# A change to a kernel

A Trainium2 kernel in Tile for eight cores. Each change is traced through the code before it is run; then its result is given, and at the end why.

## The inputs

From the reference program:

~~~python
D_MODEL = 1024
BATCH = 1
SEQ = 256
DEPTH = 2
CHUNK = 64
D_MIX = D_MODEL
D_POOL = D_MIX // 2
POOL_WINDOWS = (2, 4, 8, 16)
N_POOL_GROUPS = len(POOL_WINDOWS)
POOL_GROUP = D_POOL // N_POOL_GROUPS
D_MLSTM = D_MIX - D_POOL
N_MLSTM_HEADS = 4
MLSTM_HEAD_DIM = D_MLSTM // N_MLSTM_HEADS
CONV_WIDTH = 4
D_IN = D_POOL + 4 * D_MLSTM + 2 * N_MLSTM_HEADS
D_FF_DENSE = ((8 * D_MODEL // 3 + 127) // 128) * 128
N_EXPERTS = 8
TOP_K = 2
D_FF_EXPERT = 7 * D_MODEL // 2
N_DENSE_LAYERS = (DEPTH + 1) // 2
N_MOE_LAYERS = DEPTH // 2
ALPHA = (2 * DEPTH) ** 0.25
BETA = (8 * DEPTH) ** -0.25
LN_EPS = 1e-5
kernel_name = "hybrid_pool_mlstm_moe_deepnorm"
~~~

The reference program's inputs, by name, type and shape, before any split over the cores:

~~~text
x: bfloat16 [1, 256, 1024]
w_in: bfloat16 [2, 1024, 2568]
b_gates: bfloat16 [2, 8]
conv_w: bfloat16 [2, 4, 1024]
conv_b: bfloat16 [2, 1024]
pool_w: bfloat16 [2, 4, 128, 128]
pool_scale: bfloat16 [2, 512]
mlstm_g: bfloat16 [2, 512]
w_out: bfloat16 [2, 1024, 1024]
ln1_g: bfloat16 [2, 1024]
ln1_b: bfloat16 [2, 1024]
ln2_g: bfloat16 [2, 1024]
ln2_b: bfloat16 [2, 1024]
wg_dense: bfloat16 [1, 1024, 2816]
wu_dense: bfloat16 [1, 1024, 2816]
wd_dense: bfloat16 [1, 2816, 1024]
w_router: bfloat16 [1, 1024, 8]
b_router: bfloat16 [1, 8]
wg_exp: bfloat16 [1, 8, 1024, 3584]
wu_exp: bfloat16 [1, 8, 1024, 3584]
wd_exp: bfloat16 [1, 8, 3584, 1024]
~~~

## The kernel

This version passes the check below. Parts that the changes do not touch are left out, as marked.

~~~python
from concourse import mybir
import concourse.bass as bass
AF = mybir.ActivationFunctionType
ALU = mybir.AluOpType
AX = mybir.AxisListType
bf = mybir.dt.bfloat16
f32 = mybir.dt.float32
i32 = mybir.dt.int32
M8 = ("core_a", "core_b", "hbm")
ALPHA = 4.0 ** 0.25
EPS = 1e-5
LNEXP = "natural_log_exp_and_others"
GROUPS = [list(range(8))]
PUMPS = (0, 2, 14, 4, 21, 0, 5)
def input_shard_spec():
    return {
        "w_out": (None, None, M8),
        "wg_dense": (None, None, M8),
        "wu_dense": (None, None, M8),
        "wd_dense": (None, M8, None),
        "wg_exp": (None, None, None, "hbm"),
        "wu_exp": (None, None, None, "hbm"),
        "wd_exp": (None, None, "hbm", None),
    }
def kernel(tc, ins, outs):
    nc = tc.nc
    out = outs[0]
    V, S, G, T, SP = nc.vector, nc.scalar, nc.gpsimd, nc.tensor, nc.sync
    pid = nc.partition_id()
    hh = pid // 2
    pp = pid % 2
    NOSYNC = mybir.DependencyInfo(mybir.DependencyClass.NoSync, mybir.DependencyReason.DATA)
    SYNC = mybir.DependencyInfo(mybir.DependencyClass.Sync, mybir.DependencyReason.DATA)
    import contextlib
    es = contextlib.ExitStack()
    with es:
        cp = es.enter_context(tc.sbuf_pool(name="const", bufs=1))
        wp = es.enter_context(tc.sbuf_pool(name="wts", bufs=1))
        ap_ = es.enter_context(tc.sbuf_pool(name="act", bufs=1))
        tp = es.enter_context(tc.sbuf_pool(name="tmp", bufs=1))
        def ctile(shape, dt, name):
            return cp.tile(shape, dt, name=name)
        def act4(shape, dt, name):
            return ap_.tile(shape, dt, name=name, tag="act4", bufs=5)
        def tmp(shape, dt, name, tag=None, bufs=1):
            return tp.tile(shape, dt, name=name, tag=tag or name, bufs=bufs)
        queue, later, gates, free = [], [], [], []
        def load(dst, src):
            i = SP.dma_start(out=dst, in_=src)
            depth = 6 if len(queue) < 9 or free else (3 if len(queue) < 24 else 4)
            if len(queue) >= depth:
                tc.add_manual_dep(i.ins, queue[-depth].ins.name, SYNC, reason="throttle")
            for g in gates:
                tc.add_manual_dep(i.ins, g.ins.name, SYNC, reason="exchange first")
            gates.clear()
            queue.append(i)
            return i
        def pump(n, gate=None):
            for _ in range(min(n, len(later))):
                load(*later.pop(0)())
            if gate is not None:
                gates.append(gate)
# ... lines 63 to 67 left out
        def load_gw(l):
            load(gw[:, l], ins["w_in"][l].rearrange("(k p) f -> p k f", p=128)[:, :, 2560:2568])
        load_gw(0)
        E0 = wp.tile([128, 8, 512], bf, name="E0", tag="s0")
        E1 = wp.tile([128, 8, 512], bf, name="E1", tag="s1")
        E2 = wp.tile([128, 4, 8, 128], bf, name="E2", tag="e2")
        def win(l, col):
            return ins["w_in"][l].rearrange("(k p) f -> p k f", p=128)[:, :, bass.ds(hh * 128 + col, 128)]
        def load_win(l, E):
            load(E[:, :, 0:128], win(l, 512))
            load(E[:, :, 128:256], win(l, 1024))
            load(E[:, :, 256:384], win(l, 1536))
            load(E2[:, l], win(l, 0))
            load(E[:, :, 384:512], win(l, 2048))
        load_win(0, E0)
        def load_wout(l):
            load(E2[:, 2 + l], ins["w_out"][l].rearrange("(k p) f -> p k f", p=128))
# ... lines 85 to 89 left out
        S.dma_start(out=parC[0:64], in_=ins["conv_w"][:, :, :].rearrange("l j (c p) -> (l j c) p", p=128))
        S.dma_start(out=parC[64:80], in_=ins["conv_b"][:, :].rearrange("l (c p) -> (l c) p", p=128))
        S.dma_start(out=parC[80:88], in_=ins["pool_scale"][:, :].rearrange("l (c p) -> (l c) p", p=128))
        S.dma_start(out=parC[88:96], in_=ins["mlstm_g"][:, :].rearrange("l (c p) -> (l c) p", p=128))
        S.dma_start(out=bgraw[:], in_=ins["b_gates"][:, :].flatten().partition_broadcast(128))
        es.enter_context(tc.manual_schedule(engines={mybir.EngineType.PE}))
        ps = es.enter_context(contextlib.ExitStack())
        pA = ps.enter_context(tc.psum_pool(name="psA", bufs=1))
        def bank(shape, dt, name):
            return pA.tile(shape, dt, name=name, tag="b", bufs=7)
        def warm(n, t=None):
            if n:
                t = t if t is not None else pA.tile([128, 512], f32, name="wm", tag="f", bufs=1)
                for _ in range(n):
                    T.matmul(t[:], zerob[:, 0:128], zerob[:], start=True, stop=True)
        ident = ctile([128, 128], f32, "ident")
        identb = ctile([128, 128], bf, "identb")
# ... lines 107 to 109 left out
        epsc = ctile([128, 1], f32, "epsc")
        zerob = ctile([128, 512], bf, "zerob")
        dif = ctile([128, 384], f32, "dif")
# ... lines 113 to 130 left out
        def sel_gates(l):
            V.tensor_copy(gsel[:, l].rearrange("p k (t o) -> p k t o", o=1), gw[:, l].rearrange("p k (t c) -> p k t c", c=4)[:, :, :, bass.ds(hh, 1)])
        def make_diag(l):
            for qk in range(2):
                for j in range(4):
                    V.tensor_scalar(diag[:, l, qk, j], identb[:], cw(l, j, qk), None, ALU.mult)
        ET = mybir.EngineType
        with tc.manual_schedule(engines={ET.PE, ET.DVE, ET.Pool}):
# ... lines 139 to 186 left out
        V.tensor_tensor(out=band[:], in0=bt[:], in1=xd[:], op=ALU.subtract)
        def seq_mm(items):
            n = len(items)
            for i, (o, l, r, st) in enumerate(items):
                T.matmul(o, l, r, start=st, stop=i == n - 1, skip_group_check=True)
        stc = ctile([128, 2, 2, 33], bf, "stc")
        G.memset(stc[:], 0.0)
        def exchange(rs, rb, nm, cc, sems, dst, S4):
            rq = tmp([128, 256], bf, "rq" + nm, "rqb")
            S.activation(rq[:], rb[:], AF.Square)
# ... lines 197 to 204 left out
            cc.remote_dma_broadcast_einops(S4[:], s4[:], remote_sem=sems[1], repeat="R p t -> S p R t")
            cc.wait_inc(sems[0], 16, acquire=[dst[:]])
            cc.wait_inc(sems[1], 16, acquire=[S4[:]])
        def open_block(outs_, n):
            blk = contextlib.ExitStack()
            cc = blk.enter_context(tc.collective(replica_groups=GROUPS, shared_outs=[o[:] for o in outs_], sems=n))
            return blk, cc
# ... lines 212 to 237 left out
        def gbcols(i, l, nm):
            t = tmp([128, 8, 33], bf, "gb" + nm, "gb")
            V.memset(t[:], 0.0)
            for z in range(2):
                V.tensor_copy(t[:, :, 32 * z:32 * z + 1], par[:, (i + z) * 16 + l * 8:(i + z) * 16 + l * 8 + 8].rearrange("p (k o) -> p k o", o=1))
            return t
        def fold(W, n, gb, sc, col):
            pf = pA.tile([33, 512], f32, name="pf", tag="f", bufs=1)
            for k in range(8):
                T.matmul(pf[:, 0:n], gb[:, k], W[:, k], start=k == 0, stop=k == 7)
            V.tensor_copy(sc[:, col:col + n], pf[:, 0:n])
        def own_norm(rown, rstd, mr, i, l, nm):
            pmr = bank([128, 256], f32, "pmr" + nm)
            for b in range(2):
                T.matmul(pmr[:, b * 128:(b + 1) * 128], mr[:, b:b + 1].to_broadcast([128, 128]), ident[:], start=b == 0, stop=b == 1, skip_group_check=True)
            h = tmp([128, 256], f32, "hown" + nm, "hown", 1)
            V.tensor_tensor(out=h[:], in0=rown[:], in1=rstd[:], op=ALU.mult)
            V.tensor_tensor(out=h[:], in0=h[:], in1=pmr[:], op=ALU.subtract)
            V.tensor_scalar(h[:], h[:], hgb[:, i * 2 + l: i * 2 + l + 1], hgb[:, (i + 1) * 2 + l:(i + 1) * 2 + l + 1], ALU.mult, ALU.add)
            return h
        def mixer(l, XT, E, ln, fill, mid=None, gap=None, pumps=(0, 0)):
            U = E2[:, l]
# ... lines 260 to 391 left out
            mrow = tmp([1, 128], f32, "mrow")
            V.tensor_copy(mrow[:], mrep[0:1, bass.ds(pp * 128, 128)])
            T.matmul(psM[:], mrow[:], ones[0:1, 0:1], start=True, stop=True)
            em = tmp([128, 1], f32, "em")
            V.tensor_tensor(out=em[:], in0=psM[:], in1=bcol[:, bass.ds(pp, 1)], op=ALU.add)
            V.tensor_scalar(em[:], em[:], -40.0, None, ALU.max)
            S.activation(em[:], em[:], AF.Exp, scale=-2.0)
            kq = tmp([128, 384], bf, "kq")
            cb = lambda z: hsel[:, 16 + 2 * l + z:17 + 2 * l + z]
            V.scalar_tensor_tensor(kq[:, 0:256], psC[:, 1], cb(1), sg[:, 0:256], ALU.add, ALU.mult)
            V.scalar_tensor_tensor(kq[:, 256:384], psC[:, 0, own], cb(0), sg[:, 256:384], ALU.add, ALU.mult)
            psS = bank([128, 2, 128], f32, "psS")
            for i in range(2):
# ... lines 405 to 418 left out
            V.tensor_copy(dsq[:], psN[:, 128:129])
            V.tensor_scalar(dsq[:], dsq[:], dsq[:, 0:1], em[:, 0:1], ALU.mult, ALU.max)
            V.tensor_scalar(dn[:], dsq[:], EPS, mv[:, 1:2], ALU.mult, ALU.add)
            V.tensor_scalar(dn[:], dn[:], 1e-37, None, ALU.max)
            S.activation(dn[:], dn[:], AF.Ln)
            S.activation(dn[:], dn[:], AF.Exp, scale=-0.5)
            hn = tmp([128, 128], f32, "hnm")
            V.scalar_tensor_tensor(hn[:], psN[:, 0:128], mv[:, 0:1], so[:], ALU.subtract, ALU.mult)
            yb = tmp([128, 128], bf, "yb")
            V.tensor_scalar(yb[:], hn[:], dn[:, 0:1], None, ALU.mult)
            blks.append(opener())
            psY = bank([128, 128], bf, "psY")
            T.transpose(psY[:], yb[:], identb[:])
            ysl = V.tensor_scalar(ys[:, 1], psY[:], hsel[:, 22 + l:23 + l], None, ALU.mult)
            pump(pumps[0], ysl)
            blk, cc = blks.pop()
            yg = ygs[l]
            cc.remote_dma_broadcast_einops(yg[:], ys[:], remote_sem=cc.sems[0], repeat="R p j t -> S p R j t")
            cc.wait_inc(cc.sems[0], 16, acquire=[yg[:]])
            pump(pumps[1])
            fv = fill() if ln is None else fill(rstd, mr_)
            pX = bank([128, 256], f32, "pX")
            n = 0
            for j in range(2):
                for h in range(4):
                    T.matmul(pX[:].rearrange("p (a t) -> p a t", a=2), E2[:, 2 + l, j * 4 + h], yg[:, 2 * h:2 * h + 2, j], start=n == 0, stop=n == 7)
                    n += 1
            return blk, cc, pX, ((rstd, mr_, fv) if ln is not None else fv)
        xown = tmp([128, 256], f32, "xown")
        xg = tmp([128, 256], f32, "xg")
        V.tensor_copy(xown[:].rearrange("p (o t) -> p o t", o=1), xT[:, bass.ds(pid, 1), :])
        WG = wp.tile([128, 8, 352], bf, name="WG", tag="s2")
        WU = wp.tile([128, 8, 352], bf, name="WU", tag="s3")
        WD = wp.tile([128, 3, 1024], bf, name="WD", tag="s4")
# ... lines 453 to 461 left out
        brow = ctile([128, 8], bf, "brow")
        lnrep = ctile([128, 4, 256], bf, "lnrep")
        gwr = ctile([128, 2, 8, 8], f32, "gwr")
        gws = ctile([128, 2, 8], f32, "gws")
# ... lines 466 to 470 left out
        def later_win(l, E):
            for dst, col in ((E[:, :, 0:128], 512), (E[:, :, 128:256], 1024), (E[:, :, 256:384], 1536), (E2[:, l], 0), (E[:, :, 384:512], 2048)):
                later.append(lambda dst=dst, col=col: (dst, win(l, col)))
            later.append(lambda: (E2[:, 2 + l], ins["w_out"][l].rearrange("(k p) f -> p k f", p=128)))
# ... lines 475 to 477 left out
        def slot(shape, name):
            if name not in slot_of:
                slot_of[name] = wp.tile(shape, bf, name=name, tag=slots[len(slot_of)])
            return slot_of[name]
        def load_gu(j, z, kh):
            GUW[j] = slot([128, 2, 8, 256], "gu_%d" % j)
            x_, c = j // 7, j % 7
            src = ins[("wg_exp", "wu_exp")[z]][0, bass.ds(hh + 4 * x_, 1), kh * 512:(kh + 1) * 512, c * 256:(c + 1) * 256]
            return GUW[j][:, z, kh * 4:(kh + 1) * 4], src.rearrange("o (k p) f -> p (o k) f", p=128)
        def load_d(j, f):
            h = (j % 2) * 2
            DW[j] = slot([128, 4, 1024], "d_%d" % (j // 2))[:, h:h + 2]
            x_, r = j // 7, (j % 7) * 256 + f * 128
            src = ins["wd_exp"][0, bass.ds(hh + 4 * x_, 1), r:r + 128, :]
            return DW[j][:, f], src.rearrange("o p d -> (o p) d")
        for j in range(14):
            for z in range(2):
                for kh in range(2):
                    later.append(lambda j=j, z=z, kh=kh: load_gu(j, z, kh))
            for f in range(2):
                later.append(lambda j=j, f=f: load_d(j, f))
        SP.dma_start(out=wr[:], in_=ins["w_router"][0].rearrange("(k p) e -> p k e", p=128))
        SP.dma_start(out=brow[:], in_=ins["b_router"][0, :].partition_broadcast(128))
        for i, nm in enumerate(("ln1_g", "ln1_b", "ln2_g", "ln2_b")):
            SP.dma_start(out=lnrep[:, i], in_=ins[nm][1].rearrange("(q f) -> q f", q=4).unsqueeze(1).to_broadcast([4, 32, 256]))
        scf = tmp([33, 704], bf, "scf", "sc")
        gbs = []
        def mid0():
            psL = bank([128, 64], bf, "psL")
            T.transpose(psL[:], parL[:], identb[0:64, 0:64])
            V.tensor_copy(par[:, 0:64], psL[:])
            gbs.append(gbcols(0, 0, "10"))
        def fill0():
            V.tensor_copy(hgb[:].rearrange("p (m o) -> p m o", o=1), par[:, 0:64].rearrange("p (m c) -> p m c", c=8)[:, :, bass.ds(pid, 1)])
            V.tensor_scalar(xg[:], xown[:], ALPHA, hgb[:, 0:1], ALU.mult, ALU.mult)
            fold(WU, 352, gbs[0], scf, 352)
        ygs, blks = {}, []
        ygs[0] = act4([128, 8, 2, 128], bf, "yg0")
        R0 = act4([128, 8, 256], bf, "R0")
        S40 = tmp([128, 8, 4], f32, "S40")
        opener = lambda: open_block([ygs[0], R0, S40], 3)
        blk, cc, pX0, _ = mixer(0, xT, E0, None, fill0, mid0, lambda: fold(WG, 352, gbs[0], scf, 0), pumps=PUMPS[0:2])
        r0 = tmp([128, 256], f32, "r0", "rown", 2)
        rs = tmp([128, 256], bf, "rs0", "rs")
        V.scalar_tensor_tensor(rs[:], pX0[:], hgb[:, 0:1], xg[:], ALU.mult, ALU.add)
        rb = tmp([128, 256], bf, "rb0", "rb")
        V.scalar_tensor_tensor(rb[:], xown[:], ALPHA, pX0[:], ALU.mult, ALU.add)
        V.scalar_tensor_tensor(r0[:], xown[:], ALPHA, pX0[:], ALU.mult, ALU.add)
        exchange(rs, rb, "0", cc, cc.sems[1:], R0, S40)
        blk.close()
        pump(PUMPS[2])
        def router_params():
            for z in range(2):
                V.tensor_tensor(out=gwr[:, z], in0=wr[:], in1=par[:, z * 16 + 8:z * 16 + 16].unsqueeze(2).to_broadcast([128, 8, 8]), op=ALU.mult)
                V.tensor_reduce(gws[:, z], gwr[:, z].rearrange("p k e -> p e k"), axis=AX.X, op=ALU.add)
            pse = bank([128, 2, 8], f32, "pse")
            T.matmul(pse[:].rearrange("p z e -> p (z e)"), ones[:], gws[:].rearrange("p z e -> p (z e)"), start=True, stop=True)
            V.tensor_scalar(nse[:], pse[:, 0], -1.0, None, ALU.mult)
            V.tensor_tensor(out=ce[:], in0=pse[:, 1], in1=brow[:], op=ALU.add)
            V.memset(gwo[:], 1.0)
            V.tensor_copy(gwf[:].rearrange("p (o e) -> p o e", o=1), gwr[:, 0, bass.ds(pid, 1), :])
            V.tensor_copy(gwo[:, 0:8], gwf[:])
            V.tensor_tensor(out=gwl[:], in0=gwf[:], in1=gwo[:, 0:8], op=ALU.subtract)
        warm(5)
        sel_gates(1)
# ... lines 543 to 545 left out
        V.tensor_copy(iotab[:], iota[:])
        V.tensor_scalar(trisb[:], dif[:, 128:256], 0.0, None, ALU.is_gt)
        FT = [(0, 128), (128, 128), (256, 96)]
        pg = []
        for j, (f0, n) in enumerate(FT):
            p = bank([128, 2, 256], f32, "pg%d" % j)
            pg.append(p)
            for z, W in enumerate((WG, WU)):
                for k in range(8):
                    T.matmul(p[0:n, z], W[:, k, f0:f0 + n], R0[:, k], start=z == 0 and k == 0, stop=False, skip_group_check=True)
            if j == 1:
                rstd0, _, st0, mr0, lexp = stats(S40, 0, "0")
                pre = S.preload_act_table_set("silu_and_others")
                tc.add_manual_dep(pre.ins, lexp.ins.name, NOSYNC, reason="table")
        for j, (f0, n) in enumerate(FT):
            for z in range(2):
                T.matmul(pg[j][0:n, z], scf[:, z * 352 + f0:z * 352 + f0 + n], st0[:], start=False, stop=z == 1, skip_group_check=True)
        at = tmp([128, 3, 256], bf, "at")
        lastsilu = None
# ... lines 565 to 573 left out
        tc.add_manual_dep(pre.ins, lastsilu.ins.name, NOSYNC, reason="table")
# ... lines 575 to 579 left out
        hg0 = tmp([128, 256], f32, "hg0", "xg")
        V.tensor_scalar(hg0[:], h0[:], ALPHA, hgb[:, 4:5], ALU.mult, ALU.mult)
        fs = act4([128, 8, 256], bf, "fs")
        for i in range(4):
            fsl = (V.tensor_copy if i % 2 == 0 else S.copy)(fs[:, 2 * i:2 * i + 2], pf[i][:])
        pump(0, fsl)
        pump(PUMPS[3])
        fr = act4([128, 8, 256], bf, "fr")
        R2 = act4([128, 8, 256], bf, "R2")
        S42 = tmp([128, 8, 4], f32, "S42")
        blk, cc = open_block([fr, R2, S42], 3)
        cc.remote_dma_broadcast_einops(fr[:], fs[:], remote_sem=cc.sems[0], rearrange="R p S t -> S p R t")
        cc.wait_inc(cc.sems[0], 16, acquire=[fr[:]])
        sci = tmp([33, 642], bf, "sci", "sc")
        fold(E1, 512, gb20, sci, 0)
# ... lines 595 to 597 left out
        for r in range(8):
            T.matmul(pa[:], identb[:], fr[:, r], start=r == 0, stop=r == 7)
        r2 = tmp([128, 256], f32, "r2", "rown", 2)
        rs2 = tmp([128, 256], bf, "rs2", "rs")
        V.scalar_tensor_tensor(rs2[:], pa[:], hgb[:, 4:5], hg0[:], ALU.mult, ALU.add)
        rb2 = tmp([128, 256], bf, "rb2", "rb")
        V.scalar_tensor_tensor(rb2[:], h0[:], ALPHA, pa[:], ALU.mult, ALU.add)
        V.scalar_tensor_tensor(r2[:], h0[:], ALPHA, pa[:], ALU.mult, ALU.add)
        warm(2)
        exchange(rs2, rb2, "2", cc, cc.sems[1:], R2, S42)
        blk.close()
        pump(PUMPS[4])
        warm(4)
        def fill1(rs_, m_):
            h = own_norm(r2, rs_, m_, 2, 0, "2")
            warm(4)
            return h
        ygs[1] = act4([128, 8, 2, 128], bf, "yg1")
        RT = act4([128, 8, 148], f32, "RT")
        opener = lambda: open_block([ygs[1], RT], 2)
        blk, cc, pX1, (_, _, x1) = mixer(1, R2, E1, (S42, 1, "2", sci), fill1, pumps=PUMPS[5:7])
        selT = ctile([128, 2, 32], bf, "selT")
        selB = ctile([128, 2, 32], bf, "selB")
        s16 = ctile([128, 16], f32, "s16")
        V.memset(selT[:], 0.0)
        V.memset(selB[:], 0.0)
        V.tensor_reduce(s16[:], ident[:].rearrange("p (r q) -> p q r", q=16), axis=AX.X, op=ALU.add)
        for b in range(2):
            V.tensor_copy(selT[:, b, b * 16:(b + 1) * 16], ident[:, bass.ds(pid * 16, 16)])
            V.tensor_copy(selB[:, b, b * 16:(b + 1) * 16], s16[:])
        gm = ctile([128, 128], f32, "gm")
        V.tensor_reduce(gm[:, 0:32], ident[:].rearrange("p (r q) -> p q r", q=32), axis=AX.X, op=ALU.add)
        V.tensor_scalar(gm[:, 0:32], gm[:, 0:32], 1.0 / 1024, None, ALU.mult)
        for q in range(1, 4):
            V.tensor_copy(gm[:, q * 32:(q + 1) * 32], gm[:, 0:32])
        rb1 = tmp([128, 256], bf, "rb1", "rb")
        V.scalar_tensor_tensor(rb1[:], x1[:], ALPHA, pX1[:], ALU.mult, ALU.add)
        r1 = tmp([128, 256], f32, "r1", "rown", 2)
        V.scalar_tensor_tensor(r1[:], x1[:], ALPHA, pX1[:], ALU.mult, ALU.add)
        rl1 = tmp([128, 256], bf, "rl1", "rs")
        V.tensor_tensor(out=rl1[:], in0=r1[:], in1=rb1[:], op=ALU.subtract)
        r1q = tmp([128, 256], bf, "r1q", "rqb")
        S.activation(r1q[:], rb1[:], AF.Square)
        ptk = bank([128, 2, 128], bf, "ptk")
        for b in range(2):
            T.transpose(ptk[:, b], rb1[:, b * 128:(b + 1) * 128], identb[:])
        pl = bank([128, 2, 10], f32, "pl")
        for b in range(2):
            bs = slice(b * 128, (b + 1) * 128)
            T.matmul(pl[:, b, 0:9], rb1[:, bs], gwo[:], start=b == 0, stop=False, skip_group_check=True)
            T.matmul(pl[:, b, 0:8], rb1[:, bs], gwl[:], start=False, stop=False, skip_group_check=True)
            T.matmul(pl[:, b, 9:10], r1q[:, bs], onesb[:, 0:1], start=False, stop=False, skip_group_check=True)
            T.matmul(pl[:, b, 0:9], rl1[:, bs], gwo[:], start=False, stop=b == 1, skip_group_check=True)
        rt = tmp([128, 148], f32, "rt")
        S.copy(rt[:, 0:128].bitcast(bf), ptk[:].rearrange("p b d -> p (b d)"))
        rtl = V.tensor_copy(rt[:, 128:148], pl[:].rearrange("p b s -> p (b s)"))
        pump(0, rtl)
        cc.remote_dma_broadcast_einops(RT[:], rt[:], remote_sem=cc.sems[1], repeat="R p f -> S p R f")
        cc.wait_inc(cc.sems[1], 16, acquire=[RT[:]])
        blk.close()
        free.append(True)
        pump(len(later))
        ps.close()
        pB = es.enter_context(tc.psum_pool(name="psB", bufs=1, reuse_waits="tile"))
        gu = [pB.tile([128, 2, 256], f32, name="gu%d" % i) for i in range(4)]
        yq = [pB.tile([128, 512], f32, name="yq%d" % i) for i in range(4)]
        for t in gu + yq[2:] * 5:
            T.matmul((t[:].rearrange("p a t -> p (a t)") if t in gu else t[:]), zerob[:, 0:128], zerob[:], start=True, stop=True)
        tot = tmp([128, 2, 10], f32, "tot")
        V.tensor_reduce(tot[:].rearrange("p b s -> p (b s)"), RT[:, :, 128:148].rearrange("p r s -> p s r"), axis=AX.X, op=ALU.add)
        mu = tmp([128, 2], f32, "mu")
        V.tensor_scalar(mu[:], tot[:, :, 8], 1.0 / 1024, None, ALU.mult)
        vr = tmp([128, 2], f32, "vr")
        V.tensor_tensor(out=vr[:], in0=mu[:], in1=mu[:], op=ALU.mult)
        V.scalar_tensor_tensor(vr[:], tot[:, :, 9], 1.0 / 1024, vr[:], ALU.mult, ALU.subtract)
        V.tensor_scalar(vr[:], vr[:], 0.0, None, ALU.max)
        S.activation(vr[:], vr[:], AF.Ln, bias=epsc[:, 0:1])
        rsd = tmp([128, 2], f32, "rsd")
        S.activation(rsd[:], vr[:], AF.Exp, scale=-0.5)
        hT_tok = act4([128, 2, 1024], bf, "hT_tok")
        nmr = tmp([128, 2], f32, "nmr")
        V.scalar_tensor_tensor(nmr[:], mu[:], -1.0, rsd[:], ALU.mult, ALU.mult)
        for b in range(2):
            S.activation(hT_tok[:, b].rearrange("p (r d) -> p r d", r=8), RT[:].bitcast(bf)[:, :, b * 128:(b + 1) * 128], AF.Identity, scale=rsd[:, b:b + 1], bias=nmr[:, b:b + 1])
        lg = tmp([128, 2, 8], f32, "lg")
        mx = tmp([128, 2, 8], f32, "mx")
        for b in range(2):
            V.scalar_tensor_tensor(lg[:, b], nse[:], mu[:, b:b + 1], tot[:, b, 0:8], ALU.mult, ALU.add)
            V.scalar_tensor_tensor(lg[:, b], lg[:, b], rsd[:, b:b + 1], ce[:], ALU.mult, ALU.add)
            V.max(mx[:, b], lg[:, b])
        lo = tmp([128, 2, 2], f32, "lo")
        V.tensor_copy(lo[:].rearrange("p b (x o) -> p b x o", o=1), lg[:].rearrange("p b (x c) -> p b x c", c=4)[:, :, :, bass.ds(hh, 1)])
        sel = tmp([128, 2, 2], f32, "sel")
        V.tensor_tensor(out=sel[:], in0=lo[:], in1=mx[:, :, 1:2].to_broadcast([128, 2, 2]), op=ALU.is_ge)
        selb = tmp([128, 2, 2], bf, "selb")
        V.tensor_copy(selb[:], sel[:])
        psp = yq[1]
        mm = lambda o, a, r, st, sp: T.matmul(o, a, r, start=st, stop=sp, skip_group_check=True)
        mm(psp[:, 0:2], trisb[:], selb[:, 0], True, False)
        mm(psp[:, 2:4], trisb[:], selb[:, 1], False, False)
        mm(psp[:, 2:4], onesb[:], selb[:, 0], False, False)
        mm(psp[:, 4:6], onesb[:], selb[:, 0], False, False)
        mm(psp[:, 4:6], onesb[:], selb[:, 1], False, True)
        cnts = tmp([1, 6], i32, "cnts")
        V.tensor_scalar(cnts[0:1, 0:2], psp[0:1, 4:6], 1.0, None, ALU.max)
        pos = tmp([128, 6], f32, "pos")
        V.tensor_copy(pos[:], psp[:, 0:6])
        PBs = tmp([128, 2, 2, 2, 256], bf, "PBs", "dg")
        PB, PBw = PBs[:, 0], PBs[:, 1]
        for x_ in range(2):
            for b in range(2):
                V.tensor_scalar(PB[:, x_, b], iotab[:], pos[:, b * 2 + x_:b * 2 + x_ + 1], sel[:, b, x_:x_ + 1], ALU.is_equal, ALU.mult)
        NR, WR = {}, {}
        def count_registers(x_):
            for e, eng in (("t", T), ("v", V), ("s", S)):
                rg = eng.value_load(cnts[0:1, x_:x_ + 1], min_val=1, max_val=256)
                NR[e, x_] = eng.shape_register(x_)
                eng.move_shape([NR[e, x_]], [[(1, rg)]])
        def busy(n, t):
            for _ in range(n):
                T.matmul(t[:], zerob[:, 0:128], zerob[:], start=True, stop=True)
        busy(4, yq[2])
        count_registers(0)
        def wide_registers():
            wide = tmp([1, 2], f32, "wide")
            V.tensor_scalar(wide[:], pos[0:1, 4:6], 128.5, 511.0, ALU.is_gt, ALU.mult)
            V.tensor_scalar(cnts[0:1, 2:4], wide[:], 1.0, None, ALU.add)
            V.tensor_scalar(wide[:], pos[0:1, 4:6], 128.5, 127.0, ALU.is_gt, ALU.mult)
            V.tensor_scalar(cnts[0:1, 4:6], wide[:], 1.0, None, ALU.add)
            for e, eng in (("t", T), ("v", V), ("s", S)):
                for x_ in range(2):
                    rg = eng.value_load(cnts[0:1, 2 + x_:3 + x_], min_val=1, max_val=512)
                    WR[e, x_] = eng.shape_register(2 + x_)
                    eng.move_shape([WR[e, x_]], [[(1, rg)]])
            return [T.value_load(cnts[0:1, 4 + x_:5 + x_], min_val=1, max_val=128) for x_ in range(2)]
        cwt = tmp([128, 2, 2], f32, "cwt")
        dl = tmp([128, 2, 2], f32, "dl")
        d2 = tmp([128, 2], f32, "d2")
        V.tensor_tensor(out=dl[:], in0=lo[:], in1=mx[:, :, 0:1].to_broadcast([128, 2, 2]), op=ALU.subtract)
        S.activation(cwt[:], dl[:], AF.Exp)
        V.tensor_tensor(out=d2[:], in0=mx[:, :, 1], in1=mx[:, :, 0], op=ALU.subtract)
        S.activation(d2[:], d2[:], AF.Exp)
        S.activation(d2[:], d2[:], AF.Ln, bias=1.0)
        lexp1 = S.activation(d2[:], d2[:], AF.Exp, scale=-1.0)
        V.tensor_tensor(out=cwt[:], in0=cwt[:], in1=d2[:].unsqueeze(2).to_broadcast([128, 2, 2]), op=ALU.mult)
        heT = [act4([128, 8, 256], bf, "heT%d" % x_) for x_ in range(2)]
        def gather(x_, k2s):
            tn, vn, sn = NR["t", x_], NR["v", x_], NR["s", x_]
            for k2 in k2s:
                pgt = next_gu()
                for z in range(2):
                    k = k2 * 2 + z
                    for b in range(2):
                        T.matmul(pgt[:, z].shape_from_register(tn), hT_tok[:, b, k * 128:(k + 1) * 128], PB[:, x_, b].shape_from_register(tn), start=z == 0 and b == 0, stop=z == 1 and b == 1, skip_group_check=True)
                for z in range(2):
                    k = k2 * 2 + z
                    if z == 0:
                        V.tensor_scalar(heT[x_][:, k].shape_from_register(vn), pgt[:, z].shape_from_register(vn), pcol(0, 1, k), pcol(1, 1, k), ALU.mult, ALU.add)
                    else:
                        S.activation(heT[x_][:, k].shape_from_register(sn), pgt[:, z].shape_from_register(sn), AF.Identity, scale=pcol(0, 1, k), bias=pcol(1, 1, k))
        rot = [0]
        def next_gu():
            rot[0] += 1
            return gu[(rot[0] - 1) % 4]
        gather(0, range(4))
        busy(3, yq[2])
        hres = tmp([128, 256], f32, "hres", "xown")
        def residual():
            prs = next_gu()[:].rearrange("p a t -> p (a t)")
            for dq in range(4):
                for b in range(2):
                    T.matmul(prs[dq * 32:(dq + 1) * 32, 0:256], selT[:, b], hT_tok[:, b, dq * 256:(dq + 1) * 256], start=b == 0, stop=b == 1, skip_group_check=True)
            V.tensor_tensor(out=hres[:], in0=prs[:, 0:256], in1=lnrep[:, 0], op=ALU.mult)
            G.tensor_tensor(out=hres[:], in0=hres[:], in1=lnrep[:, 1], op=ALU.add)
            G.tensor_scalar(hres[:], hres[:], ALPHA, None, ALU.mult)
        pre = S.preload_act_table_set("silu_and_others")
        tc.add_manual_dep(pre.ins, lexp1.ins.name, NOSYNC, reason="table")
        yTs, yb = [], []
        def result_tiles():
            x_ = len(yb)
            yTs.append(act4([128, 8, 256], bf, "yT_%d" % x_))
            G.memset(yTs[x_][:], 0.0)
            yb.append(act4([128, 2, 1024], bf, "yb_%d" % x_))
            G.memset(yb[x_][:, 1], 0.0)
        PT = tmp([128, 2, 2, 256], bf, "PT")
        aTs = {}
        def gate_up(i):
            x_, fi = i // 14, i % 14
            W, f, tn = GUW[x_ * 7 + fi // 2], fi % 2, NR["t", x_]
            vn, sn = NR["v", x_], NR["s", x_]
            p = next_gu()
            for z in range(2):
                for k in range(8):
                    T.matmul(p[:, z].shape_from_register(tn), W[:, z, k, f * 128:(f + 1) * 128], heT[x_][:, k].shape_from_register(tn),
                             start=z == 0 and k == 0, stop=z == 1 and k == 7, skip_group_check=True)
            g = tmp([128, 256], bf, "ms", "gsl", 3)
            act = S.activation(g[:], p[:, 0], AF.Silu)
            aT = tmp([128, 256], bf, "aT", bufs=6)
            V.tensor_tensor(out=aT[:], in0=g[:], in1=p[:, 1], op=ALU.mult)
            aTs[i] = aT
            return act
        def down(i):
            x_, fi = i // 14, i % 14
            d, f, tn = DW[x_ * 7 + fi // 2], fi % 2, NR["t", x_]
            aT = aTs.pop(i)
            for c in range(8):
                T.matmul(yq[c // 2][:, (c % 2) * 256:(c % 2 + 1) * 256].shape_from_register(tn), d[:, f, c * 128:(c + 1) * 128], aT[:].shape_from_register(tn),
                         start=fi == 0 and c % 2 == 0, stop=fi == 13 and c % 2 == 1, skip_group_check=True)
            if fi == 13:
                vn, sn = NR["v", x_], NR["s", x_]
                for c in range(8):
                    src, dst = yq[c // 2][:, (c % 2) * 256:(c % 2 + 1) * 256], yTs[x_][:, c]
                    if c % 2 == 0:
                        V.tensor_copy(dst.shape_from_register(vn), src.shape_from_register(vn))
                    else:
                        S.activation(dst.shape_from_register(sn), src.shape_from_register(sn), AF.Copy)
        def token_major(x_, banks):
            T.move_shape([NR["t", 0]], [[(1, half_n[x_])]])
            y, vw, sw = yb[x_], WR["v", x_], WR["s", x_]
            for h in range(2):
                pb = banks[h][:].bitcast(bf)
                for c in range(4):
                    T.transpose(pb[:, c * 128:(c + 1) * 128], yTs[x_][:, h * 4 + c, 0:128], identb[:])
                (V.tensor_copy if h == 0 else S.copy)(y[:, 0, h * 512:(h + 1) * 512], pb[:, 0:512])
            for h in range(2):
                pb = banks[2 + h]
                for c in range(4):
                    T.matmul(pb[:, c * 128:(c + 1) * 128].shape_from_register(NR["t", 0]), yTs[x_][:, h * 4 + c, 128:256], identb[:].shape_from_register(NR["t", 0]),
                             start=c == 0, stop=c == 3, skip_group_check=True)
                if h == 0:
                    V.tensor_copy(y[:, 1, 0:512].shape_from_register(vw), pb[:].shape_from_register(vw))
                else:
                    S.activation(y[:, 1, 512:1024].shape_from_register(sw), pb[:].shape_from_register(sw), AF.Copy)
        sbank = {}
        def scatter(q, x_):
            b, dh = q // 2, q % 2
            if q not in sbank:
                sbank[q] = next_gu()[:].rearrange("p a t -> p (a t)")
            pv, tw = sbank[q], WR["t", x_]
            T.matmul(pv, PT[:, x_, 0, b * 128:(b + 1) * 128], yb[x_][:, 0, dh * 512:(dh + 1) * 512], start=x_ == 0, stop=False, skip_group_check=True)
            T.matmul(pv.shape_from_register(tw), PT[:, x_, 1, b * 128:(b + 1) * 128], yb[x_][:, 1, dh * 512:(dh + 1) * 512].shape_from_register(tw), start=False, stop=x_ == 1, skip_group_check=True)
        todo = []
        for i in range(28):
            lastsilu = gate_up(i)
            todo.append(i)
            if i == 3:
                count_registers(1)
            if 5 <= i < 9:
                gather(1, [i - 5])
            if i in (9, 15):
                result_tiles()
            if i == 20:
                residual()
            if i == 22:
                for x_ in range(2):
                    for b in range(2):
                        V.tensor_scalar(PBw[:, x_, b], PB[:, x_, b], cwt[:, b, x_:x_ + 1], None, ALU.mult)
                ptt = next_gu()[:].rearrange("p a t -> p (a t)").bitcast(bf)
                for x_ in range(2):
                    for st_ in range(2):
                        for b in range(2):
                            o = (x_ * 2 + st_) * 256 + b * 128
                            T.transpose(ptt[:, o:o + 128], PBw[:, x_, b, st_ * 128:(st_ + 1) * 128], identb[:])
                V.tensor_copy(PT[:].rearrange("p x s t -> p (x s t)"), ptt[:])
            if i == 11:
                half_n = wide_registers()
            if i == 18:
                token_major(0, [next_gu()[:].rearrange("p a t -> p (a t)") for _ in range(4)])
            if i != 17:
                while todo and i - todo[0] >= 3:
                    down(todo.pop(0))
        for q in range(4):
            if todo:
                down(todo.pop(0))
            scatter((0, 2, 1, 3)[q], 0)
        token_major(1, yq)
        pre = S.preload_act_table_set(LNEXP)
        tc.add_manual_dep(pre.ins, lastsilu.ins.name, NOSYNC, reason="table")
        os_ = act4([128, 2, 1024], bf, "os")
        for q in (0, 2, 1, 3):
            b, dh = q // 2, q % 2
            scatter(q, 1)
            (V.tensor_copy if b == 0 else S.copy)(os_[:, b, dh * 512:(dh + 1) * 512], sbank[q])
        orv = act4([128, 2, 1024], bf, "orv")
        oe = act4([128, 8, 256], bf, "oe")
        blk, cc = open_block([orv, oe], 2)
        cc.remote_dma_broadcast_einops(orv[:], os_[:], remote_sem=cc.sems[0], rearrange="R (S q) b f -> S (R q) b f")
        cc.wait_inc(cc.sems[0], 16, acquire=[orv[:]])
        pfi = yq[0]
        for dq in range(4):
            for b in range(2):
                T.matmul(pfi[dq * 32:(dq + 1) * 32, 0:256], selB[:, b], orv[:, b, dq * 256:(dq + 1) * 256], start=b == 0, stop=b == 1, skip_group_check=True)
        rf = tmp([128, 256], f32, "rf", "mean")
        st = tmp([128, 2], f32, "stf")
        V.scalar_tensor_tensor(rf[:], pfi[:, 0:256], 1.0, hres[:], ALU.mult, ALU.add, accum_out=st[:, 0:1])
        rq = tmp([128, 256], f32, "rq", "rstd")
        S.activation(rq[:], rf[:], AF.Square, accum_out=st[:, 1:2])
        pst = yq[1]
        T.matmul(pst[:, 0:2], gm[:], st[:], start=True, stop=True)
        mvf = tmp([128, 2], f32, "mvf")
        V.tensor_copy(mvf[:], pst[:, 0:2])
        vf = tmp([128, 1], f32, "vf")
        V.tensor_tensor(out=vf[:], in0=mvf[:, 0:1], in1=mvf[:, 0:1], op=ALU.mult)
        V.tensor_tensor(out=vf[:], in0=mvf[:, 1:2], in1=vf[:], op=ALU.subtract)
        V.tensor_scalar(vf[:], vf[:], 0.0, None, ALU.max)
        S.activation(vf[:], vf[:], AF.Ln, bias=epsc[:, 0:1])
        S.activation(vf[:], vf[:], AF.Exp, scale=-0.5)
        V.scalar_tensor_tensor(rf[:], rf[:], mvf[:, 0:1], lnrep[:, 2], ALU.subtract, ALU.mult)
        of = tmp([128, 256], bf, "of")
        V.scalar_tensor_tensor(of[:], rf[:], vf[:, 0:1], lnrep[:, 3], ALU.mult, ALU.add)
        cc.remote_dma_broadcast_einops(oe[:], of[:], remote_sem=cc.sems[1], repeat="R p f -> S p R f")
        cc.wait_inc(cc.sems[1], 16, acquire=[oe[:]])
        blk.close()
        n = 0
        for dq in range(4):
            for b in range(2):
                (SP, S)[n % 2].dma_start(out=out[0, b * 128:(b + 1) * 128, dq * 256:(dq + 1) * 256].rearrange("(r q) f -> q r f", q=16),
                                        in_=oe[dq * 32 + b * 16:dq * 32 + b * 16 + 16])
                n += 1
~~~

## The check

Each version is built for the chip and then run in the instruction-level simulator with its race detector on. The run must end, and the outputs must be finite and agree with the reference within bounds. A version can fail by a data race, a semaphore race, a deadlock, NaN or inf, wrong values, a read of memory that it has not written, or a refusal by the build. The simulator fills memory that was never written with NaN and refuses most reads of bytes that still belong to an earlier tile. Tile gives a tile its slot at its first write; tiles of one tag take their slots in the order in which the code first writes them, while other ready work may be reordered; a deadlock over slots is found when the kernel is built.

## Change 1, to the kernel above

~~~diff
--- before.py
+++ after.py
@@ -619,11 +619,10 @@
         selT = ctile([128, 2, 32], bf, "selT")
         selB = ctile([128, 2, 32], bf, "selB")
         s16 = ctile([128, 16], f32, "s16")
-        V.memset(selT[:], 0.0)
         V.memset(selB[:], 0.0)
         V.tensor_reduce(s16[:], ident[:].rearrange("p (r q) -> p q r", q=16), axis=AX.X, op=ALU.add)
         for b in range(2):
-            V.tensor_copy(selT[:, b, b * 16:(b + 1) * 16], ident[:, bass.ds(pid * 16, 16)])
+            V.tensor_scalar(selT[:, b], dif[:, bass.ds(pid * 32 + 128 - 128 * b, 32)], 0.0, None, ALU.is_equal)
             V.tensor_copy(selB[:, b, b * 16:(b + 1) * 16], s16[:])
         gm = ctile([128, 128], f32, "gm")
         V.tensor_reduce(gm[:, 0:32], ident[:].rearrange("p (r q) -> p q r", q=32), axis=AX.X, op=ALU.add)
@@ -698,7 +697,7 @@
         mm(psp[:, 2:4], onesb[:], selb[:, 0], False, False)
         mm(psp[:, 4:6], onesb[:], selb[:, 0], False, False)
         mm(psp[:, 4:6], onesb[:], selb[:, 1], False, True)
-        cnts = tmp([1, 6], i32, "cnts")
+        cnts = tmp([1, 2], i32, "cnts")
         V.tensor_scalar(cnts[0:1, 0:2], psp[0:1, 4:6], 1.0, None, ALU.max)
         pos = tmp([128, 6], f32, "pos")
         V.tensor_copy(pos[:], psp[:, 0:6])
@@ -708,28 +707,23 @@
             for b in range(2):
                 V.tensor_scalar(PB[:, x_, b], iotab[:], pos[:, b * 2 + x_:b * 2 + x_ + 1], sel[:, b, x_:x_ + 1], ALU.is_equal, ALU.mult)
         NR, WR = {}, {}
-        def count_registers(x_):
-            for e, eng in (("t", T), ("v", V), ("s", S)):
+        counts = {}
+        def count_registers(x_, engines):
+            for e, eng in engines:
                 rg = eng.value_load(cnts[0:1, x_:x_ + 1], min_val=1, max_val=256)
+                counts[e, x_] = rg
                 NR[e, x_] = eng.shape_register(x_)
                 eng.move_shape([NR[e, x_]], [[(1, rg)]])
         def busy(n, t):
             for _ in range(n):
                 T.matmul(t[:], zerob[:, 0:128], zerob[:], start=True, stop=True)
         busy(4, yq[2])
-        count_registers(0)
-        def wide_registers():
-            wide = tmp([1, 2], f32, "wide")
-            V.tensor_scalar(wide[:], pos[0:1, 4:6], 128.5, 511.0, ALU.is_gt, ALU.mult)
-            V.tensor_scalar(cnts[0:1, 2:4], wide[:], 1.0, None, ALU.add)
-            V.tensor_scalar(wide[:], pos[0:1, 4:6], 128.5, 127.0, ALU.is_gt, ALU.mult)
-            V.tensor_scalar(cnts[0:1, 4:6], wide[:], 1.0, None, ALU.add)
-            for e, eng in (("t", T), ("v", V), ("s", S)):
-                for x_ in range(2):
-                    rg = eng.value_load(cnts[0:1, 2 + x_:3 + x_], min_val=1, max_val=512)
-                    WR[e, x_] = eng.shape_register(2 + x_)
-                    eng.move_shape([WR[e, x_]], [[(1, rg)]])
-            return [T.value_load(cnts[0:1, 4 + x_:5 + x_], min_val=1, max_val=128) for x_ in range(2)]
+        count_registers(0, (("t", T), ("v", V), ("s", S)))
+        def wide_registers(x_, engines, reg, n):
+            for e, eng in engines:
+                WR[e, x_] = eng.shape_register(reg)
+                rg = (counts[e, x_] - 1) // 128 * (n - 1) + 1
+                eng.move_shape([WR[e, x_]], [[(1, rg)]])
         cwt = tmp([128, 2, 2], f32, "cwt")
         dl = tmp([128, 2, 2], f32, "dl")
         d2 = tmp([128, 2], f32, "d2")
@@ -751,7 +745,7 @@
                         T.matmul(pgt[:, z].shape_from_register(tn), hT_tok[:, b, k * 128:(k + 1) * 128], PB[:, x_, b].shape_from_register(tn), start=z == 0 and b == 0, stop=z == 1 and b == 1, skip_group_check=True)
                 for z in range(2):
                     k = k2 * 2 + z
-                    if z == 0:
+                    if k2 % 2 == 0:
                         V.tensor_scalar(heT[x_][:, k].shape_from_register(vn), pgt[:, z].shape_from_register(vn), pcol(0, 1, k), pcol(1, 1, k), ALU.mult, ALU.add)
                     else:
                         S.activation(heT[x_][:, k].shape_from_register(sn), pgt[:, z].shape_from_register(sn), AF.Identity, scale=pcol(0, 1, k), bias=pcol(1, 1, k))
@@ -760,16 +754,17 @@
             rot[0] += 1
             return gu[(rot[0] - 1) % 4]
         gather(0, range(4))
-        busy(3, yq[2])
+        count_registers(1, (("t", T),))
+        busy(2, yq[2])
         hres = tmp([128, 256], f32, "hres", "xown")
         def residual():
-            prs = next_gu()[:].rearrange("p a t -> p (a t)")
+            prs = yq[1]
             for dq in range(4):
                 for b in range(2):
                     T.matmul(prs[dq * 32:(dq + 1) * 32, 0:256], selT[:, b], hT_tok[:, b, dq * 256:(dq + 1) * 256], start=b == 0, stop=b == 1, skip_group_check=True)
             V.tensor_tensor(out=hres[:], in0=prs[:, 0:256], in1=lnrep[:, 0], op=ALU.mult)
-            G.tensor_tensor(out=hres[:], in0=hres[:], in1=lnrep[:, 1], op=ALU.add)
-            G.tensor_scalar(hres[:], hres[:], ALPHA, None, ALU.mult)
+            V.tensor_tensor(out=hres[:], in0=hres[:], in1=lnrep[:, 1], op=ALU.add)
+            V.tensor_scalar(hres[:], hres[:], ALPHA, None, ALU.mult)
         pre = S.preload_act_table_set("silu_and_others")
         tc.add_manual_dep(pre.ins, lexp1.ins.name, NOSYNC, reason="table")
         yTs, yb = [], []
@@ -807,12 +802,14 @@
                 vn, sn = NR["v", x_], NR["s", x_]
                 for c in range(8):
                     src, dst = yq[c // 2][:, (c % 2) * 256:(c % 2 + 1) * 256], yTs[x_][:, c]
-                    if c % 2 == 0:
+                    if c // 2 % 2 == 0:
                         V.tensor_copy(dst.shape_from_register(vn), src.shape_from_register(vn))
                     else:
                         S.activation(dst.shape_from_register(sn), src.shape_from_register(sn), AF.Copy)
         def token_major(x_, banks):
-            T.move_shape([NR["t", 0]], [[(1, half_n[x_])]])
+            w = WR["t", x_]
+            wide_registers(x_, (("t", T),), 0, 128)
+            half_n, WR["t", x_] = WR["t", x_], w
             y, vw, sw = yb[x_], WR["v", x_], WR["s", x_]
             for h in range(2):
                 pb = banks[h][:].bitcast(bf)
@@ -822,7 +819,7 @@
             for h in range(2):
                 pb = banks[2 + h]
                 for c in range(4):
-                    T.matmul(pb[:, c * 128:(c + 1) * 128].shape_from_register(NR["t", 0]), yTs[x_][:, h * 4 + c, 128:256], identb[:].shape_from_register(NR["t", 0]),
+                    T.matmul(pb[:, c * 128:(c + 1) * 128].shape_from_register(half_n), yTs[x_][:, h * 4 + c, 128:256], identb[:].shape_from_register(half_n),
                              start=c == 0, stop=c == 3, skip_group_check=True)
                 if h == 0:
                     V.tensor_copy(y[:, 1, 0:512].shape_from_register(vw), pb[:].shape_from_register(vw))
@@ -834,20 +831,23 @@
             if q not in sbank:
                 sbank[q] = next_gu()[:].rearrange("p a t -> p (a t)")
             pv, tw = sbank[q], WR["t", x_]
-            T.matmul(pv, PT[:, x_, 0, b * 128:(b + 1) * 128], yb[x_][:, 0, dh * 512:(dh + 1) * 512], start=x_ == 0, stop=False, skip_group_check=True)
-            T.matmul(pv.shape_from_register(tw), PT[:, x_, 1, b * 128:(b + 1) * 128], yb[x_][:, 1, dh * 512:(dh + 1) * 512].shape_from_register(tw), start=False, stop=x_ == 1, skip_group_check=True)
+            T.matmul(pv, PT[:, x_, 0].rearrange("s (r b q) -> s b r q", b=2, q=16)[:, b], yb[x_][:, 0, dh * 512:(dh + 1) * 512], start=x_ == 0, stop=False, skip_group_check=True)
+            T.matmul(pv.shape_from_register(tw), PT[:, x_, 1].rearrange("s (r b q) -> s b r q", b=2, q=16)[:, b], yb[x_][:, 1, dh * 512:(dh + 1) * 512].shape_from_register(tw), start=False, stop=x_ == 1, skip_group_check=True)
+        os_ = wp.tile([128, 2, 1024], bf, name="os", tag="x5")
+        orv = wp.tile([128, 2, 1024], bf, name="orv", tag="x6")
+        oe = wp.tile([128, 8, 256], bf, name="oe", tag="x7")
         todo = []
         for i in range(28):
             lastsilu = gate_up(i)
             todo.append(i)
             if i == 3:
-                count_registers(1)
+                count_registers(1, (("v", V), ("s", S)))
             if 5 <= i < 9:
                 gather(1, [i - 5])
             if i in (9, 15):
                 result_tiles()
             if i == 20:
-                residual()
+                blk, cc = open_block([orv, oe], 2)
             if i == 22:
                 for x_ in range(2):
                     for b in range(2):
@@ -860,7 +860,8 @@
                             T.transpose(ptt[:, o:o + 128], PBw[:, x_, b, st_ * 128:(st_ + 1) * 128], identb[:])
                 V.tensor_copy(PT[:].rearrange("p x s t -> p (x s t)"), ptt[:])
             if i == 11:
-                half_n = wide_registers()
+                for x_ in range(2):
+                    wide_registers(x_, (("t", T), ("v", V), ("s", S)), 2 + x_, 512)
             if i == 18:
                 token_major(0, [next_gu()[:].rearrange("p a t -> p (a t)") for _ in range(4)])
             if i != 17:
@@ -873,16 +874,14 @@
         token_major(1, yq)
         pre = S.preload_act_table_set(LNEXP)
         tc.add_manual_dep(pre.ins, lastsilu.ins.name, NOSYNC, reason="table")
-        os_ = act4([128, 2, 1024], bf, "os")
         for q in (0, 2, 1, 3):
             b, dh = q // 2, q % 2
             scatter(q, 1)
             (V.tensor_copy if b == 0 else S.copy)(os_[:, b, dh * 512:(dh + 1) * 512], sbank[q])
-        orv = act4([128, 2, 1024], bf, "orv")
-        oe = act4([128, 8, 256], bf, "oe")
-        blk, cc = open_block([orv, oe], 2)
         cc.remote_dma_broadcast_einops(orv[:], os_[:], remote_sem=cc.sems[0], rearrange="R (S q) b f -> S (R q) b f")
         cc.wait_inc(cc.sems[0], 16, acquire=[orv[:]])
+        residual()
+        busy(5, yq[2])
         pfi = yq[0]
         for dq in range(4):
             for b in range(2):
@@ -897,10 +896,9 @@
         mvf = tmp([128, 2], f32, "mvf")
         V.tensor_copy(mvf[:], pst[:, 0:2])
         vf = tmp([128, 1], f32, "vf")
-        V.tensor_tensor(out=vf[:], in0=mvf[:, 0:1], in1=mvf[:, 0:1], op=ALU.mult)
-        V.tensor_tensor(out=vf[:], in0=mvf[:, 1:2], in1=vf[:], op=ALU.subtract)
-        V.tensor_scalar(vf[:], vf[:], 0.0, None, ALU.max)
-        S.activation(vf[:], vf[:], AF.Ln, bias=epsc[:, 0:1])
+        V.scalar_tensor_tensor(vf[:], mvf[:, 0:1], mvf[:, 0:1], mvf[:, 1:2], ALU.mult, ALU.subtract)
+        V.tensor_scalar(vf[:], vf[:], 0.0, None, ALU.min)
+        S.activation(vf[:], vf[:], AF.Ln, bias=epsc[:, 0:1], scale=-1.0)
         S.activation(vf[:], vf[:], AF.Exp, scale=-0.5)
         V.scalar_tensor_tensor(rf[:], rf[:], mvf[:, 0:1], lnrep[:, 2], ALU.subtract, ALU.mult)
         of = tmp([128, 256], bf, "of")
@@ -908,9 +906,6 @@
         cc.remote_dma_broadcast_einops(oe[:], of[:], remote_sem=cc.sems[1], repeat="R p f -> S p R f")
         cc.wait_inc(cc.sems[1], 16, acquire=[oe[:]])
         blk.close()
-        n = 0
         for dq in range(4):
-            for b in range(2):
-                (SP, S)[n % 2].dma_start(out=out[0, b * 128:(b + 1) * 128, dq * 256:(dq + 1) * 256].rearrange("(r q) f -> q r f", q=16),
-                                        in_=oe[dq * 32 + b * 16:dq * 32 + b * 16 + 16])
-                n += 1
+            (SP, S, G, SP)[dq].dma_start(out=out[0, :, dq * 256:(dq + 1) * 256].rearrange("(r q) f -> q r f", q=32),
+                                         in_=oe[dq * 32:(dq + 1) * 32])
~~~

### Trace

1. Hunks in order.
 - selT: one compare against `dif`, memset dropped.
 - `cnts` shrinks to [1,2]; `counts` keeps the loaded registers.
 - `wide_registers` computes widths from `counts` instead of loading them.
 - `gather` and `down` choose the evacuating engine per bank.
 - T's x=1 count loads right after `gather(0)`, with one fewer busy matmul.
 - `residual` moves from i=20 to after the `orv` exchange, into yq[1], its Pool ops now on V.
 - `token_major` writes shape register 0 through `wide_registers`.
 - `scatter` takes strided PT columns.
 - `os`, `orv` and `oe` move from act4 to wp tags x5, x6, x7; the block opens at i=20.
 - The variance is computed with its sign reversed; stores become four DMAs on SP, S, G, SP.

2. selT. `trisb` compares `dif[:, 128:256]` with 0 to make a strict triangle, so the zero of `dif` lies at column 128+p. The fill of `dif` is left out. Start column is pid*32+128-128*b. For pid 0, b=0 it is 128..159, giving ones at p=j. For pid 0, b=1 it is 0..31, all zeros. For pid 7, b=1 it is 224..255, giving p=96+j, token 224+j. For pid 7, b=0 it is 352..383, inside the 384 columns, with no zero for p<128. Each compare writes all 32 columns, so no byte relied on the memset. Row j is token pid*32+j.

3. Does the rest agree on that token order? `"s (r b q) -> s b r q"` with b=2, q=16 gives r=8; output partition r*16+q in half b is token r*32+b*16+q. Both scatter matmuls use it, 128 columns each. The exchange sends partitions S*16..S*16+15 to core S, at R*16+q. `selB` puts p%16==q into column b*16+q, so pfi row dq*32+b*16+q is token S*32+b*16+q, equal to pid*32+j. The output view has q=32, row r*32+q, from oe partition dq*32+q, source r. Shapes are [32,8,256] on both sides. First core, token 0; last core, token 255. The strided stationary operand keeps partitions in dim 0 and later dims step within the row, which is the form the Trainium skill's SBUF page allows.

4. Widths. `(counts[e, x_] - 1) // 128 * (n - 1) + 1`: count 1 gives 1, 128 gives 1, 129 gives 512 (or 128 with n=128), 256 gives 512. The old `> 128.5` test gives the same. Are all `counts` keys present? x=0 is loaded on T, V, S before `gather(0)`; t,1 after it; v,1 and s,1 at i=3. `gather(1)` starts at i=5 and widths at i=11. Only columns 0 and 1 of `cnts` are now read, both written by the one `V.tensor_scalar`.

5. Shape register 0 on T. `token_major(0)` overwrites it at i=18. Its last expert-0 user is `down(13)`: at i=16, 16-13=3, so it has run; i=17 skips, and at i=18 only indices 14 and up remain, on register 1. PE is in manual schedule, so that is the order. `w` is saved and restored, so scatter's `WR["t", x_]` stays register 2+x_, while `half_n` holds register 0. The call for x=1 rewrites register 0 after all downs. Values match uses.

6. PSUM. gu is [128,2,256] f32, 2048 bytes, one bank. With `k2 % 2` one engine reads both halves; `c // 2 % 2` likewise gives each yq bank one reader. `residual` no longer takes a gu, so rotation shifts by one, but four consecutive `next_gu` calls for sbank still give four distinct banks and none follows them. yq[1] in `residual` comes after `token_major(1, yq)` evacuated it; its readers are tracked. The four dq outputs are separate quadrants, each starting at b=0. pst reuses yq[1] only after `st`, which depends on rf and hence hres. `busy(5, yq[2])` follows the V copy out of yq[2].

7. act4 slots, five of them. Does holding hT_tok until the end starve the tag? At i=9 the tiles are hT_tok, heT0, heT1, yT_0, yb_0. At i=15 yT_1 needs a slot: heT0's last reader is `gate_up(13)`, so it is free. yb_1 then needs one: hT_tok is held by `residual`, heT1 by `gate_up(27)`, yb_0 by scatter. yT_0's last reader is `token_major(0)` at i=18, which uses yb_0 and gu banks, not yb_1. So the Pool memset of yb_1 waits until then, and yb_1 is needed only at `token_major(1)`. Allocation is from a free pool, so yT_1 need not take hT_tok's slot. No further act4 tile follows, because os, orv and oe have left. The circle would close only if a slot were bound in strict rotation, which the allocation does not do.

8. Tags x5 to x7. The list `slots` is left out, so which weights share these tags is not visible. All `later` loads, and hence first writes of weight tiles, are traced before the loop, so os, orv and oe come after them in each tag. Each is 4096 bytes, against 8192 for a gu or d tile. If weights occupy them, os waits for their last PE read, at or before the last `down`, and os is written after that. orv and oe are held by the opening of the block; no PE instruction before `pfi` depends on them, so a late release would delay but not form a loop.

9. Block. The previous block closes before `free.append`, so only this one is open. Two sems carry one wait of 16 each, on orv and oe, with the send from os_ after its copies. No other collective lies between i=20 and the send.

10. Variance. `scalar_tensor_tensor` gives mean*mean - E[x²] = -var; min with 0; `Ln` with scale -1.0 and bias eps gives ln(var+eps). Since the argument is at least 1e-5, no NaN. `hres` uses V in place with f32 tiles and bf16 lnrep, all SBUF after the first op, which has one PSUM input. It is written before rf reads it.

11. Stores. Four DMAs cover disjoint 256-column ranges and read oe after `wait_inc` and close. G with matching shapes is a plain SWDGE copy.

12. Weighing. The riskiest access is hT_tok read by the late `residual` while yT_1 and yb_1 seek slots; heT0's last read at i=13 and yT_0's at i=18 free enough. The unseen tags are the remaining doubt. The token permutation is consistent at all four ends. The forecast is a pass.

Verdict before the run: it passes the check (chance of passing: 80 in 100).

### Result

The version was refused by the build.

~~~text
AssertionError: matmul: the stationary operand (lhsT) lowers to [[1024, 128], [32, 8], [1, 16]], which must be a [K, M] pattern with exactly one free dimension (got 3 dims including the partition dim); slice or rearrange lhsT so its free dims merge (the compiler back end: "RHS AP can only have one free dimension")
~~~

## Trying a fix

The message refuses a stationary operand that lowers to [[1024, 128], [32, 8], [1, 16]]. `PT` has 2*2*256 = 1024 elements per partition. In both matmuls of `scatter`, the change's `rearrange("s (r b q) -> s b r q", b=2, q=16)[:, b]` leaves r with step 32, count 8 and q with step 1, count 16. These cannot merge, because 16 contiguous columns are followed by a gap of 16. Outside DoubleRow, a stationary operand may have only one free dimension once its dims have merged. The token order r*32+b*16+q is still needed by `selT` and the stores. A repair can therefore place each half's 128 columns contiguously in that order. The copy from `ptt` to `PT` is one place that serves all eight scatter calls; reverting only the slices would mismatch the stores.

~~~diff
--- before.py
+++ after.py
@@ -832,6 +832,6 @@
                 sbank[q] = next_gu()[:].rearrange("p a t -> p (a t)")
             pv, tw = sbank[q], WR["t", x_]
-            T.matmul(pv, PT[:, x_, 0].rearrange("s (r b q) -> s b r q", b=2, q=16)[:, b], yb[x_][:, 0, dh * 512:(dh + 1) * 512], start=x_ == 0, stop=False, skip_group_check=True)
-            T.matmul(pv.shape_from_register(tw), PT[:, x_, 1].rearrange("s (r b q) -> s b r q", b=2, q=16)[:, b], yb[x_][:, 1, dh * 512:(dh + 1) * 512].shape_from_register(tw), start=False, stop=x_ == 1, skip_group_check=True)
+            T.matmul(pv, PT[:, x_, 0, b * 128:(b + 1) * 128], yb[x_][:, 0, dh * 512:(dh + 1) * 512], start=x_ == 0, stop=False, skip_group_check=True)
+            T.matmul(pv.shape_from_register(tw), PT[:, x_, 1, b * 128:(b + 1) * 128], yb[x_][:, 1, dh * 512:(dh + 1) * 512].shape_from_register(tw), start=False, stop=x_ == 1, skip_group_check=True)
         os_ = wp.tile([128, 2, 1024], bf, name="os", tag="x5")
         orv = wp.tile([128, 2, 1024], bf, name="orv", tag="x6")
@@ -859,5 +859,6 @@
                             o = (x_ * 2 + st_) * 256 + b * 128
                             T.transpose(ptt[:, o:o + 128], PBw[:, x_, b, st_ * 128:(st_ + 1) * 128], identb[:])
-                V.tensor_copy(PT[:].rearrange("p x s t -> p (x s t)"), ptt[:])
+                for b in range(2):
+                    V.tensor_copy(PT[:].rearrange("p x s (b r q) -> p (x s) b r q", b=2, q=16)[:, :, b], ptt.rearrange("p (g r b q) -> p g r b q", g=4, b=2, q=16)[:, :, :, b])
             if i == 11:
                 for x_ in range(2):
~~~

Both scatter operands become 128 contiguous columns, one free dimension. Each of the two copies has shape [128, 4, 8, 16] on both sides and together they write all 1024 columns of `PT`; column b*128+r*16+q gets token r*32+b*16+q. Three free dimensions per copy keep the patterns small. The remaining risk is a fault hidden behind the refusal: the slots of tags x5 to x7, the late read of `hT_tok`, or the early block. None shows a circle in the printed lines, so a pass is more likely. Chance of passing: 77 in 100.

The patched version passed the check.

The run confirms that the patched version builds and passes, with the new token order kept from `scatter` through to the stores; it was not run on a chip. The patch cures the fault for the check. The change keeps all it set out to do. The price is a second `V.tensor_copy` out of `ptt` in place of one. No other printed stationary operand needs mending. No hunk was tested alone.

## Why change 1 failed

The deciding rule is the one the build states: lhsT must be a [K, M] pattern with exactly one free dimension. Before the change, both `scatter` matmuls sliced `b * 128:(b + 1) * 128`, one contiguous run, and `ptt` was copied plainly, under the older token order. Both changed matmuls break the rule and the message gives no offset; likely it is the first, reached at `scatter(0, 0)`.

On a chip. The build refuses this version, so no program exists and nothing reaches a chip.

The trace in hindsight. Step 3 went wrong. It met the strided operand and closed it with "keeps partitions in dim 0 and later dims step within the row, which is the form the Trainium skill's SBUF page allows". That page's rule concerns which partitions an operand reaches, not how many free dims a stationary operand may have. The step assumed that a legal access pattern is a legal lhsT.

The printed code gave a warning: moving operands take two free dims, as in `yg[:, 2 * h:2 * h + 2, j]`, while every other printed stationary operand reduces to one.

The token arithmetic of steps 2 and 3 recounts correctly, and the patched version keeps that order. Step 12 placed the risk in the `act4` slots and the unseen tags; the patched version keeps those lines, and the check passed.

To carry over. When a change puts a `rearrange` on a matmul's stationary operand, write out its [step, count] pairs and check that the free dims merge into one; a partition-legal pattern is not enough.
